# A change to a kernel

A Trainium2 kernel in Tile for eight cores. Each change is traced through the code before it is run; then its result is given, and at the end why.

## The inputs

From the reference program:

~~~python
D_MODEL = 1024
BATCH = 1
SEQ = 512
DEPTH = 2
CHUNK = 64
Q_BLOCK = 128
N_MIXERS = 2
N_CONV_LAYERS = (DEPTH + 1) // 2
N_ATTN_LAYERS = DEPTH // 2
CONV_WIDTH = 31
N_HEADS = 8
HEAD_DIM = D_MODEL // N_HEADS // 2
V_DIM = 2 * HEAD_DIM
N_GROUPS = 4
EXPERTS_PER_GROUP = 8
N_EXPERTS = N_GROUPS * EXPERTS_PER_GROUP
TOP_K = 2
D_EXPERT = D_MODEL // 2
ROW_BLOCK = 256
EPS = 1e-6
kernel_name = "hybrid_conv_diffattn_hmoe"
_drawn_inputs = setup_float32
def setup_float32(seed: int = 0) -> dict:
    key = jax.random.key(0)
    ks = iter(jax.random.split(key, 32))
    f32 = jnp.float32
    def nrm(shape, scale):
        return jax.random.normal(next(ks), shape, f32) * scale
    def gain(shape):
        return 1.0 + nrm(shape, 0.02)
    D, NC, NA = D_MODEL, N_CONV_LAYERS, N_ATTN_LAYERS
    return {
        "x": nrm((BATCH, SEQ, D), 1.0),
        "norm1_g": gain((DEPTH, D)),
        "norm2_g": gain((DEPTH, D)),
        "conv_w_in": nrm((NC, D, 2 * D), D ** -0.5),
        "conv_b_in": nrm((NC, 2 * D), 0.02),
        "conv_dw": nrm((NC, CONV_WIDTH, D), CONV_WIDTH ** -0.5),
        "conv_dw_b": nrm((NC, D), 0.02),
        "conv_ln_g": gain((NC, D)),
        "conv_ln_b": nrm((NC, D), 0.02),
        "conv_w_out": nrm((NC, D, D), D ** -0.5),
        "conv_b_out": nrm((NC, D), 0.02),
        "attn_w_qkv": nrm((NA, D, 3 * D), D ** -0.5),
        "attn_q_g": gain((NA, HEAD_DIM)),
        "attn_k_g": gain((NA, HEAD_DIM)),
        "attn_lq1": nrm((NA, HEAD_DIM), 0.1),
        "attn_lk1": nrm((NA, HEAD_DIM), 0.1),
        "attn_lq2": nrm((NA, HEAD_DIM), 0.1),
        "attn_lk2": nrm((NA, HEAD_DIM), 0.1),
        "attn_subln_g": gain((NA, V_DIM)),
        "attn_w_o": nrm((NA, D, D), D ** -0.5),
        "moe_w_grp": nrm((DEPTH, D, N_GROUPS), D ** -0.5),
        "moe_b_grp": nrm((DEPTH, N_GROUPS), 0.01),
        "moe_w_exp": nrm((DEPTH, D, N_EXPERTS), D ** -0.5),
        "moe_b_exp": nrm((DEPTH, N_EXPERTS), 0.01),
        "moe_w1": nrm((DEPTH, N_EXPERTS, D, D_EXPERT), D ** -0.5),
        "moe_w3": nrm((DEPTH, N_EXPERTS, D, D_EXPERT), D ** -0.5),
        "moe_w2": nrm((DEPTH, N_EXPERTS, D_EXPERT, D), D_EXPERT ** -0.5),
    }
def setup_float32(seed=0):
    import zlib
    import numpy as np
    out = dict(_drawn_inputs(seed))
    spreads = {}
    factors = {'attn_q_g': 4.045,
     'attn_k_g': 3.078,
     'attn_lq1': 5.234,
     'attn_subln_g': 2.832,
     'moe_b_grp': 8.0,
     'moe_b_exp': 3.95}
    for name, (base, spread) in spreads.items():
        noise = np.random.default_rng([zlib.crc32(name.encode()), seed]).standard_normal(out[name].shape)
        drawn = base * np.exp(spread * noise) if base else spread * noise
        out[name] = __import__('jax').numpy.asarray(drawn.astype(out[name].dtype))
    for name, factor in factors.items():
        out[name] = (out[name] * factor).astype(out[name].dtype)
    return out
def setup_inputs():
    return {k: jnp.asarray(v).astype(jnp.bfloat16) for k, v in setup_float32(0).items()}
~~~

## The kernel

This version passes the check below. Parts that the changes do not touch are left out, as marked.

~~~python
import math
import concourse.bass as bass
import concourse.tile as tile
from concourse import mybir
from concourse.kernels.custom_comms.mesh import (
    tile_mesh_allgather_device,
    tile_mesh_alltoall_device,
)
F32 = mybir.dt.float32
BF = mybir.dt.bfloat16
FH = mybir.dt.float16
I32 = mybir.dt.int32
AF = mybir.ActivationFunctionType
OP = mybir.AluOpType
AX = mybir.AxisListType
E8 = ("core_a", "core_b", "hbm")
GROUPS = [list(range(8))]
EPS = 1e-6
LAM_INIT = 0.8 - 0.6 * math.exp(-0.3)
ENGINES = [getattr(mybir.EngineType, n) for n in ("Pool", "Activation", "PE", "DVE", "SP")]
CW = 31
NDVE = 8
CAP = 64
D = 1024
K8 = 8
def input_shard_spec():
    return {
        "moe_w1": (None, E8, None, None),
        "moe_w3": (None, E8, None, None),
        "moe_w2": (None, E8, None, None),
        "conv_dw": (None, None, E8),
        "conv_dw_b": (None, E8),
    }
SET_EXP = "natural_log_exp_and_others"
SET_SILU = "silu_and_others"
SET_SIG = "sigmoid_and_others"
class Act:
    def __init__(self, tc):
        self.tc, self.nc = tc, tc.nc
        self.since, self.pre = [], None
    def _order(self, a, b):
        self.tc.add_manual_dep(
            a.ins,
            b.ins.name,
            mybir.DependencyInfo(mybir.DependencyClass.NoSync, mybir.DependencyReason.DATA),
            reason="activation table",
        )
    def table(self, name):
        i = self.nc.scalar.preload_act_table_set(name)
        for p in self.since + ([self.pre] if self.pre is not None else []):
            self._order(i, p)
        self.since, self.pre = [], i
    def fence(self):
        self.since, self.pre = [], None
    def _add(self, i):
        if self.pre is not None:
            self._order(i, self.pre)
        self.since.append(i)
        return i
    def activation(self, *a, **k):
        return self._add(self.nc.scalar.activation(*a, **k))
    def copy(self, *a, **k):
        return self._add(self.nc.scalar.copy(*a, **k))
class Kern:
    def __init__(self, tc, ins, outs):
        self.tc, self.nc, self.ins, self.out = tc, tc.nc, ins, outs[0]
        self.act = Act(tc)
        self.wq = []
    def ps(self, shape, dt=F32, name="p"):
        return self.psA.tile(shape, dt, tag="p", name=name)
    def pss(self, shape, dt=F32, name="s"):
        return self.psB.tile(shape, dt, tag="s", bufs=1, name=name)
    def rstd(self, out, ss, n):
        nc = self.nc
        lt = self.tmp.tile(list(out.shape), F32, tag="lnt%d" % out.free_size(), name="lnt")
        self.act.activation(lt[:], ss, AF.Ln, bias=self.eps[: out.shape[0], :], scale=1.0 / n)
        self.act.activation(out, lt[:], AF.Exp, scale=-0.5)
    def warm(self, src, n, after=None):
        for i in range(n):
            m = self.nc.tensor.matmul(self.wps[:, 0 : src.free_size()], self.ones128[:], src, start=True, stop=True)
            if after is not None:
                self.order(m, after)
    def order(self, a, b):
        self.tc.add_manual_dep(
            a.ins,
            b.ins.name,
            mybir.DependencyInfo(mybir.DependencyClass.NoSync, mybir.DependencyReason.DATA),
            reason="order",
        )
    def build(self):
        tc, nc, ins = self.tc, self.nc, self.ins
        from contextlib import ExitStack
        with ExitStack() as st:
            P = lambda name, bufs: st.enter_context(tc.sbuf_pool(name=name, bufs=bufs))
            self.const = P("const", 1)
            self.wpool = P("wpool", 4)
            self.big = P("big", 1)
            self.tmp = P("tmp", 2)
            self.psA = st.enter_context(tc.psum_pool(name="psA", bufs=6))
            self.psB = st.enter_context(tc.psum_pool(name="psB", bufs=1))
            self.wps = self.psB.tile([128, 512], F32, tag="warm", name="wps")
# ... lines 102 to 106 left out
    def setup(self):
        tc, nc, ins = self.tc, self.nc, self.ins
        c = self.const
        scr = self.wpool.tile([128, 12288], BF, tag="w", name="scr")
        self.x_all = scr[:, 0:4096].rearrange("p (a b) -> p a b", a=4)
        self.xT = scr[:, 4096:8192].rearrange("p (a b) -> p a b", a=8)
        self.wg = scr[:, 8192:12288].rearrange("p (i a b) -> p i a b", i=2, a=8)
        sa = self.big.tile([128, 4096], BF, tag="a8", bufs=1, name="sa")
        sb = self.big.tile([128, 4096], BF, tag="b8", bufs=1, name="sb")
        n = CW - 1 + 512
        self.u32 = sa[:, 0 : 2 * n].bitcast(F32)
        self.uhi, self.ulo = sa[:, 2 * n : 3 * n], sa[:, 3 * n : 4 * n]
        k84 = lambda ap: ap.rearrange("p (k t) -> p k t", k=8)
        self.shi, self.slo = k84(sa[:, 2304:2816]), k84(sa[:, 2816:3328])
        self.vs, self.vr = k84(sb[:, 0:1024].bitcast(F32)), k84(sb[:, 1024:2048].bitcast(F32))
        self.vh, self.sq = k84(sb[:, 2048:2560].bitcast(FH)), k84(sb[:, 2560:3072].bitcast(FH))
        self.junk = self.big.tile([128, 2, D], BF, tag="xg", name="junk")
        for t in range(4):
# ... lines 125 to 127 left out
        def ident(dt, name):
            t = c.tile([128, 128], dt, name=name)
            nc.gpsimd.memset(t[:], 1.0)
            nc.gpsimd.affine_select(
                out=t[:], in_=t[:], compare_op=OP.is_equal, fill=0.0, base=0, pattern=[[-1, 128]], channel_multiplier=1
            )
            return t
        self.ones128 = c.tile([128, 128], BF, name="ones128")
        nc.vector.memset(self.ones128[:], 1.0 / 128)
        self.zero = c.tile([128, 512], BF, name="zero")
        nc.vector.memset(self.zero[:], 0.0)
        self.warm(self.zero[:], 5)
        self.id_bf = ident(BF, "id_bf")
        rows = self.rows = c.tile([128, 128], BF, name="rows")
        rowb = self.rowb = c.tile([128, 128], BF, name="rowb")
        nc.vector.memset(rows[:], 0.0)
        nc.vector.memset(rowb[:], 0.0)
        r = lambda ap: ap.rearrange("(k p) -> k p", p=128)
        g = nc.gpsimd
        a = nc.scalar
        a.dma_start(out=rows[0:8, :], in_=r(ins["norm1_g"][0, :]))
        a.dma_start(out=rows[26:57, :], in_=ins["conv_dw"][0, :, :])
        a.dma_start(out=rows[57:58, :], in_=ins["conv_dw_b"][0:1, :])
        nc.sync.dma_start(out=rowb[24:25, :], in_=ins["conv_b_in"][0:1, bass.ds(pid * 128, 128)])
        nc.sync.dma_start(out=rowb[25:26, :], in_=ins["conv_b_in"][0:1, bass.ds(pid * 128 + 1024, 128)])
        self.id_f = ident(F32, "id_f")
        g.dma_start(out=rowb[8:16, :], in_=r(ins["conv_ln_g"][0, :]))
# ... lines 155 to 159 left out
        self.w_in = self.big.tile([128, K8, 256], BF, tag="Y", name="w_in")
# ... lines 161 to 164 left out
        self.xo = c.tile([128, 512], BF, name="xo")
# ... lines 166 to 170 left out
        self.w_out = self.big.tile([128, K8, D], BF, tag="wo", name="w_out")
        for k in range(K8):
            self.wload(self.w_out[:, k, :], ins["conv_w_out"][0, k * 128 : k * 128 + 128, :])
        def bc(vec, name):
            t = c.tile([128, 512], BF, name=name)
            for h in range(2):
                nc.gpsimd.dma_start(
                    out=t[h * 64 : h * 64 + 64, :],
                    in_=vec[:, h * 512 : h * 512 + 512].to_broadcast([64, 512]),
                )
            return t
# ... lines 182 to 185 left out
        for l in range(2):
            w = c.tile([128, K8, 36], BF, name="wr%d" % l)
            nc.gpsimd.dma_start(out=w[:, :, 0:4], in_=ins["moe_w_grp"][l].rearrange("(k p) n -> p k n", p=128))
            nc.gpsimd.dma_start(out=w[:, :, 4:36], in_=ins["moe_w_exp"][l].rearrange("(k p) n -> p k n", p=128))
            b = c.tile([128, 36], BF, name="br%d" % l)
            nc.gpsimd.dma_start(out=b[:, 0:4], in_=ins["moe_b_grp"][l : l + 1, :].to_broadcast([128, 4]))
            nc.gpsimd.dma_start(out=b[:, 4:36], in_=ins["moe_b_exp"][l : l + 1, :].to_broadcast([128, 32]))
            self.wr.append(w)
            self.br.append(b)
        lv = c.tile([128, 4, 64], BF, name="lv")
        for i, n in enumerate(["attn_lq1", "attn_lk1", "attn_lq2", "attn_lk2"]):
            nc.gpsimd.dma_start(out=lv[:, i, :], in_=ins[n][0:1, :].to_broadcast([128, 64]))
        self.lv = lv
        self.wqkv = c.tile([128, K8, 384], BF, name="wqkv")
        self.eps = c.tile([128, 1], F32, name="eps")
        nc.vector.memset(self.eps[:], EPS)
        self.mean_w = c.tile([128, 128], BF, name="mean_w")
        nc.vector.memset(self.mean_w[:], 1.0 / 1024)
        self.id_h = ident(FH, "id_h")
        self.ones_f = c.tile([128, 128], F32, name="ones_f")
        nc.vector.memset(self.ones_f[:], 1.0)
        self.msq_w = c.tile([128, 128], BF, name="msq_w")
        nc.vector.memset(self.msq_w[:], 0.25)
        self.pair = c.tile([128, 128], F32, name="pair")
# ... lines 210 to 213 left out
        self.E = c.tile([128, 64], BF, name="E")
        for p0 in (0, 64):
            nc.vector.tensor_copy(self.E[p0 : p0 + 64, :], idf[p0 : p0 + 64, p0 : p0 + 64])
        self.U = c.tile([128, 128], BF, name="U")
        self.ones0 = c.tile([128, 128], BF, name="ones0")
        nc.gpsimd.memset(self.U[:], 1.0)
        for h in range(2):
            s = self.U[:, h * 64 : h * 64 + 64]
            nc.gpsimd.affine_select(
                out=s, in_=s, compare_op=OP.is_ge, fill=0.0, base=-1, pattern=[[1, 64]], channel_multiplier=-1
            )
        nc.vector.memset(self.ones0[0:64, :], 1.0)
        nc.vector.memset(self.ones0[64:128, :], 0.0)
        self.blk64 = c.tile([128, 128], BF, name="blk64")
        nc.vector.memset(self.blk64[:], 0.0)
        for i in range(2):
            nc.vector.memset(self.blk64[i * 64 : i * 64 + 64, i * 64 : i * 64 + 64], 1.0 / 64)
        self.iota1 = c.tile([128, CAP], FH, name="iota1")
        nc.gpsimd.iota(self.iota1[:], [[1, CAP]], base=1, channel_multiplier=0, allow_small_or_imprecise_dtypes=True)
        self.mL = c.tile([128, 128], BF, name="mL")
        self.mR = c.tile([128, 64], BF, name="mR")
        nc.gpsimd.memset(self.mL[:], 0.0)
        for c0 in range(2):
            nc.gpsimd.memset(self.mL[c0 * 64 : c0 * 64 + 1, 0:64], 1.0)
        nc.gpsimd.memset(self.mR[:], -1e30)
    def wload(self, out, in_, after=None):
        i = self.nc.sync.dma_start(out=out, in_=in_)
        if after is not None:
            self.tc.add_manual_dep(
# ... lines 243 to 247 left out
        elif len(self.wq) >= 4:
            self.tc.add_manual_dep(
# ... lines 250 to 253 left out
            )
        self.wq.append(i)
    def load_experts(self, l):
        ins = self.ins
        res = []
        for e in range(4):
            w = self.wpool.tile([128, 12288], BF, tag="w", name="w%d%d" % (l, e))
            w1 = w[:, 0:4096].rearrange("p (k f) -> p k f", k=8)
            w3 = w[:, 4096:8192].rearrange("p (k f) -> p k f", k=8)
            w2 = w[:, 8192:12288].rearrange("p (k f) -> p k f", k=4)
            res.append((w1, w3, w2))
        def chunks():
            for e in range(4):
                for wt, n, step in zip(res[e], ("moe_w1", "moe_w3", "moe_w2"), (2, 2, 1)):
                    src = ins[n][l, e].rearrange("(k p) f -> p k f", p=128)
                    for k in range(0, wt.shape[1], step):
                        after = yield
                        self.wload(wt[:, k : k + step, :], src[:, k : k + step, :], after)
        it = chunks()
        next(it)
        return res, it
    def issue(self, it, n, after=None):
        for _ in range(n):
            try:
                it.send(after)
            except StopIteration:
                return
            after = None
    def conv(self):
        tc, nc, ins = self.tc, self.nc, self.ins
        c, tmp = self.const, self.tmp
# ... lines 285 to 293 left out
        cols = self.cols = c.tile([128, 128], F32, name="cols")
        nc.vector.tensor_copy(cols[:], tp[:])
        self.c_g1 = cols[:, 0:8]
        self.warm(self.zero[:], 4, lastt)
        tq = self.pss([128, 2, 128], BF, name="tq")
        for hh in range(2):
            for p0 in (0, 64):
                nc.tensor.transpose(tq[p0 : p0 + 64, hh, :], self.rows[:, hh * 64 : hh * 64 + 64], self.id_bf[:])
        NPE = CW - NDVE
        tap2 = c.tile([128, 2, NPE, 2], BF, name="tap2")
        nc.vector.tensor_copy(tap2[:], tq[:, :, 26 + NDVE : 26 + CW].unsqueeze(3).to_broadcast([128, 2, NPE, 2]))
        whi, wlo = self.wg[:, 0], self.wg[:, 1]
        for k in range(K8):
# ... lines 307 to 309 left out
            nc.vector.scalar_tensor_tensor(
                wlo[:, k, :], self.w_in[:, k, :], self.c_g1[:, k : k + 1], whi[:, k, :], op0=OP.mult, op1=OP.subtract
            )
        ss = c.tile([128, 4], F32, name="ssx")
        rs = c.tile([128, 4], F32, name="rsx")
# ... lines 315 to 321 left out
        for k in range(K8):
            if k == 4:
                prs = self.ps([128, 512], name="prs")
                rr4 = tmp.tile([128, 4, 128], F32, tag="f512", bufs=4, name="rr4")
# ... lines 326 to 335 left out
        self.dg = self.big.tile([128, 2 * NPE, 64], BF, tag="pp", name="dg")
# ... lines 337 to 344 left out
        colb = c.tile([128, 128], F32, name="colb")
# ... lines 346 to 348 left out
        self.qg = c.tile([128, 1], F32, name="qg")
        nc.vector.tensor_scalar(self.qg[:], colb[:, 58:59], 0.125, None, op0=OP.mult)
        self.kg = colb[:, 59:60]
        self.sg = c.tile([128, 1], F32, name="sg")
        nc.vector.tensor_scalar(self.sg[:], colb[:, 60:61], 1.0 - LAM_INIT, None, op0=OP.mult)
        rsb = tmp.tile([128, 512], F32, tag="f512", bufs=4, name="rsb")
# ... lines 355 to 357 left out
        gv = tmp.tile([128, 512], F32, tag="f512", bufs=4, name="gv")
        av = tmp.tile([128, 512], F32, tag="f512", bufs=4, name="av")
        sg = tmp.tile([128, 512], F32, tag="f512", bufs=4, name="sg")
        PAD = CW - 1
# ... lines 362 to 379 left out
        acc = tmp.tile([128, 512], F32, tag="f512", bufs=4, name="acc")
# ... lines 381 to 412 left out
        mean = tmp.tile([128, 64], F32, tag="mean", bufs=1, name="mean")
        nm2 = tmp.tile([128, 64], F32, tag="nm2", bufs=1, name="nm2")
        var = tmp.tile([128, 64], F32, tag="var", bufs=1, name="var")
        rl = tmp.tile([128, 64], F32, tag="rl", bufs=1, name="rl")
# ... lines 417 to 419 left out
        lt = tmp.tile([128, 64], F32, tag="lt64", bufs=1, name="lt64")
# ... lines 421 to 424 left out
        z = tmp.tile([128, 8, 64], F32, tag="f512", bufs=4, name="z")
# ... lines 426 to 429 left out
        s32 = tmp.tile([128, 8, 64], F32, tag="f512", bufs=4, name="s32")
        shi, slo = self.shi, self.slo
        py = self.ps([128, 512], name="py")
# ... lines 433 to 443 left out
        xb = tmp.tile([128, 512], F32, tag="f512", bufs=4, name="xb")
        nc.gpsimd.tensor_tensor(xb[:], self.xo[:], self.b_out[:], op=OP.add)
        self.xr = c.tile([128, 512], F32, name="xr")
# ... lines 447 to 465 left out
    def norm_own(self, g, name, lo=False):
        nc, tmp = self.nc, self.tmp
        ss = tmp.tile([128, 2], F32, tag="ss1", name="ss1")
        junk = tmp.tile([128, 512], BF, tag="junk5", bufs=1, name="junk5")
# ... lines 470 to 475 left out
        rs = tmp.tile([128, 1], F32, tag="rs1", name="rs1")
        self.rstd(rs[:], pt[:], D)
        h = tmp.tile([128, 512], FH, tag="hown", bufs=1, name=name)
# ... lines 479 to 481 left out
        h32 = tmp.tile([128, 512], F32, tag="f512", bufs=4, name="h32")
        nc.vector.scalar_tensor_tensor(h[:], self.xr[:], rs[:], g[:], op0=OP.mult, op1=OP.mult)
        nc.vector.scalar_tensor_tensor(h32[:], self.xr[:], rs[:], g[:], op0=OP.mult, op1=OP.mult)
        hl = tmp.tile([128, 512], FH, tag="hlo", bufs=1, name="hl")
        nc.vector.tensor_tensor(hl[:], h32[:], h[:], op=OP.subtract)
        return h, hl
    def own_T(self, h):
        nc = self.nc
        tp = self.ps([128, 4, 128], FH, name="tph")
        for j in range(4):
            nc.tensor.transpose(tp[:, j, :], h[:, j * 128 : j * 128 + 128], self.id_h[:])
        hT = self.tmp.tile([128, 4, 128], FH, tag="hTo", bufs=1, name="hTo")
        nc.vector.tensor_copy(hT[:], tp[:])
        return hT
    def route(self, l, hs):
        nc, tmp = self.nc, self.tmp
        T = lambda n, w=1: tmp.tile([128, w], F32, tag=n, name=n, bufs=1)
        pl = self.pss([128, 36], name="pl")
        for i, h in enumerate(hs):
# ... lines 501 to 503 left out
            hd = tmp.tile([128, 8, 64], FH, tag="hd", bufs=2, name="hd")
            for d in range(2):
                ot, it = hd[:, d * 4 : d * 4 + 4, :], tp[:, :, d * 64 : d * 64 + 64]
                if d:
                    self.act.copy(ot, it)
                else:
                    nc.vector.tensor_copy(ot, it)
            for k in range(8):
                for d in range(2):
                    nc.tensor.matmul(
# ... lines 514 to 517 left out
                        stop=k == 7 and i == len(hs) - 1,
                        skip_group_check=True,
                    )
        self.warm(hd[:].rearrange("p k t -> p (k t)"), 9)
        lg = T("lg", 36)
        nc.vector.tensor_tensor(lg[:], pl[:], self.br[l][:], op=OP.add)
        gm, ngm = T("gm"), T("ngm")
        nc.vector.reduce_max(gm[:], lg[:, 0:4], axis=AX.X)
        nc.vector.tensor_scalar(ngm[:], gm[:], -1.0, None, op0=OP.mult)
        ge, gs = T("ge", 4), T("gs")
        self.act.activation(ge[:], lg[:, 0:4], AF.Exp, bias=ngm[:], accum_out=gs[:])
        pen = T("pen", 4)
        nc.vector.tensor_scalar(pen[:], lg[:, 0:4], gm[:], 1e30, op0=OP.is_ge, op1=OP.mult)
        ml = T("ml", 32)
        nc.vector.scalar_tensor_tensor(
            ml[:].rearrange("p (g e) -> p g e", g=4),
            pen[:].unsqueeze(2).to_broadcast([128, 4, 8]),
            -1e30,
            lg[:, 4:36].rearrange("p (g e) -> p g e", g=4),
            op0=OP.add,
            op1=OP.add,
        )
        m8 = T("m8", 8)
        nc.vector.max(m8[:], ml[:])
        nm1 = T("nm1")
        nc.vector.tensor_scalar(nm1[:], m8[:, 0:1], -1.0, None, op0=OP.mult)
# ... lines 544 to 546 left out
        nc.vector.scalar_tensor_tensor(
            exm[:], ml[:], m8[:, 1:2], ex[:], op0=OP.is_ge, op1=OP.mult, accum_out=sm[:]
        )
        den, rden = T("den"), T("rden")
        nc.vector.tensor_tensor(den[:], sm[:], gs[:], op=OP.mult)
        nc.vector.reciprocal(rden[:], den[:])
        gates = T("gates", 32)
        nc.vector.tensor_scalar(gates[:], exm[:], rden[:], None, op0=OP.mult)
        return gates
    def onehot(self, pos2, n, name):
        nc = self.nc
        P = self.big.tile([128, n, CAP], FH, tag="pp", name="P" + name)
        step = n // 2
        for i in range(0, n, step):
            self.last_eq = nc.vector.tensor_tensor(
                P[:, i : i + step, :].rearrange("p n (a b) -> p n a b", b=2),
                pos2[:, i : i + step, :].unsqueeze(2).to_broadcast([128, step, CAP // 2, 2]),
                self.iota1[:].rearrange("p (a b) -> p a b", b=2).unsqueeze(1).to_broadcast([128, step, CAP // 2, 2]),
                op=OP.is_equal,
            )
        return P
    def moe(self, l):
        tc, nc, ins = self.tc, self.nc, self.ins
        c, tmp = self.const, self.tmp
# ... lines 571 to 573 left out
        else:
            W = self.W1
        h, hl = self.norm_own(self.g2[l], "h2", lo=l == 0)
        hall = self.big.tile([128, 8, 512], FH, tag="a8", bufs=1, name="hall")
        tile_mesh_allgather_device(tc, hall[:], h[:], "R p f -> S p R f", replica_groups=GROUPS)
        gates = self.route(l, [h] if hl is None else [h, hl])
        gr = tmp.tile([128, 8, 4], F32, tag="gr", bufs=1, name="gr")
        tile_mesh_alltoall_device(tc, gr[:], gates[:].rearrange("p (s e) -> p s e", s=8), replica_groups=GROUPS, stream="gates")
        self.act.table(SET_SILU)
        m = tmp.tile([128, 8, 4], BF, tag="m", bufs=1, name="m")
        nc.vector.tensor_scalar(m[:], gr[:], 0.0, None, op0=OP.is_gt)
        pp = self.pss([128, 8, 4], name="pp")
        nc.tensor.matmul(pp[:], self.U[:], m[:], start=True, stop=False, skip_group_check=True)
        for s in range(1, 8):
            nc.tensor.matmul(
                pp[:, s:8, :], self.ones0[:], m[:, 0 : 8 - s, :], start=False, stop=s == 7, skip_group_check=True
            )
        posm = tmp.tile([128, 32], F32, tag="posm", bufs=1, name="posm")
        pos2 = tmp.tile([128, 32, 2], FH, tag="pos2", bufs=1, name="pos2")
        flat = lambda t: t[:].rearrange("p r e -> p (r e)")
        nc.vector.scalar_tensor_tensor(posm[:], flat(pp), 1.0, flat(m), op0=OP.add, op1=OP.mult)
        nc.vector.tensor_copy(pos2[:], posm[:].unsqueeze(2).to_broadcast([128, 32, 2]))
        P = self.onehot(pos2, 32, "m")
        gate = self.last_eq
        grh = tmp.tile([64, 8, 4], FH, tag="grh", bufs=1, name="grh")
        nc.vector.tensor_copy(grh[:], gr[0:64, :, :])
        pn = self.pss([128, 4], name="pn")
        for r in range(8):
            nc.tensor.matmul(pn[:], self.ones0[:], m[:, r, :], start=r == 0, stop=r == 7)
        cf = tmp.tile([1, 12], F32, tag="cf", bufs=1, name="cf")
        ci = tmp.tile([1, 5], I32, tag="ci", bufs=1, name="ci")
        cmpj = tmp.tile([1, 4, 7], F32, tag="cmpj", bufs=1, name="cmpj")
        thr = self.thr
        nc.vector.tensor_tensor(
            cmpj[:], pn[0:1, :].unsqueeze(2).to_broadcast([1, 4, 7]), thr[:].unsqueeze(1).to_broadcast([1, 4, 7]), op=OP.is_gt
        )
        nc.vector.reduce_sum(cf[:, 0:4], cmpj[:], axis=AX.X)
        nc.vector.reduce_sum(cf[:, 5:6], cf[:, 0:4], axis=AX.X)
        nc.vector.tensor_scalar(cf[:, 6:7], cf[:, 5:6], 1.0, 5.0, op0=OP.is_gt, op1=OP.mult)
        nc.vector.scalar_tensor_tensor(
            cf[:, 8:12], cf[:, 0:4], 1.0, self.iota1[0:1, 0:4], op0=OP.mult, op1=OP.mult, accum_out=cf[:, 7:8]
        )
        nc.vector.tensor_scalar(cf[:, 4:5], cf[:, 7:8], cf[:, 6:7], 5.0, op0=OP.max, op1=OP.min)
        nc.vector.tensor_copy(ci[:], cf[:, 0:5])
        P4 = P[:].rearrange("p (r e) c -> p r (e c)", e=4)
        xg = self.big.tile([128, 8, 4, CAP], FH, tag="xg", name="xg")
        self.gather(hall, P4, 4, xg)
        if l == 0:
            wq = ins["attn_w_qkv"][0].rearrange("(k p) n -> p k n", p=128)
            for a in range(3):
                self.wload(
                    self.wqkv[:, :, a * 128 : a * 128 + 128],
                    wq[:, :, bass.ds(self.pid * 128 + a * 1024, 128)],
                    after=gate if a == 0 else None,
                )
            self.w_o = self.big.tile([128, K8, D], BF, tag="wo", name="w_o")
            for k in range(K8):
                self.wload(self.w_o[:, k, :], ins["attn_w_o"][0, k * 128 : k * 128 + 128, :])
        GT = self.big.tile([128, 2, 8, 64], FH, tag="GT", name="GT")
        gps = self.pss([128, 2, 4], name="gps")
        gsl = tmp.tile([128, 2], F32, tag="gsl", bufs=1, name="gsl")
        Y = self.big.tile([128, 2, D], BF, tag="Y", name="Y")
        for ep in range(2):
            hid = []
            for e in (2 * ep, 2 * ep + 1):
                hid.append(self.ffn_in(W[e], lambda k, e=e: xg[:, k, e, :]))
                if e == 2:
                    case = nc.values_load(ci[0:1, 4:5], min_val=0, max_val=5)
                    tc.switch_hint({en: case for en in ENGINES}, 6, label="rounds%d" % l)
            pair = lambda r: P4[0:64, r, ep * 128 : ep * 128 + 128]
            tp = self.ps([128, 8, 64], FH, name="tpg")
            for r in range(8):
                nc.tensor.transpose(tp[:, r, :], pair(r), self.id_h[0:64, 0:64])
                nc.tensor.matmul(
                    gps[:, ep, :], pair(r), grh[:, r, :], start=r == 0, stop=r == 7, skip_group_check=True
                )
            nc.vector.tensor_copy(GT[:, ep, :, :], tp[:])
            for i in range(2):
                sl = slice(i * 64, i * 64 + 64)
                nc.vector.tensor_copy(gsl[sl, ep : ep + 1], gps[sl, ep, 2 * ep + i : 2 * ep + i + 1])
            yp = [self.ps([128, 512], name="yp%d" % h2) for h2 in range(2)]
            for f in range(4):
                for h2 in range(2):
                    for i in range(2):
                        nc.tensor.matmul(
                            yp[h2][i * 64 : i * 64 + 64, :],
                            hid[i][:, f, :],
                            W[2 * ep + i][2][:, f, h2 * 512 : h2 * 512 + 512],
                            start=f == 0,
                            stop=f == 3,
                            skip_group_check=True,
                        )
            g1 = gsl[:, ep : ep + 1]
            nc.vector.tensor_scalar(Y[:, ep, 0:512], yp[0][:], g1, None, op0=OP.mult)
            self.act.activation(Y[:, ep, 512:1024], yp[1][:], AF.Copy, scale=g1)
        part = self.big.tile([128, 8, 512], BF, tag="b8", bufs=1, name="part")
        self.act.fence()
        for arm in tc.Switch(case, 6, hint="rounds%d" % l):
            extra = None
            if 1 <= arm <= 4:
                extra = self.extra_round(W, arm - 1, posm, grh, hall)
            self.combine(GT, Y, extra, part)
            self.warm(part[:, 7, :], 6)
            if arm == 5:
                for e in range(4):
                    nv = nc.values_load(ci[0:1, e : e + 1], min_val=0, max_val=7)
                    with tc.For_i(0, nv, 1) as _:
                        self.combine(None, None, self.extra_round(W, e, posm, grh, hall), part)
        self.act.fence()
        if l == 0:
            one = tmp.tile([1, 1], F32, tag="one", bufs=1, name="one")
            self.act.copy(one[:], part[0:1, 0, 0:1])
            self.act.table(SET_EXP)
        recv = self.big.tile([128, 8, 512], BF, tag="a8", bufs=1, name="recv")
        nh = 2
        w = 512 // nh
        for c0 in range(nh):
            cs = slice(c0 * w, c0 * w + w)
            tile_mesh_alltoall_device(
                tc, recv[:, :, cs], part[:, :, cs], replica_groups=GROUPS, stream="sum%d" % c0
            )
        for c0 in range(nh):
# ... lines 696 to 699 left out
            if l == 0:
                i = nc.vector.tensor_tensor(self.xr[:, cs], self.xr[:, cs], pr[:], op=OP.add)
                if c0 == 1:
                    self.W1, self.it1 = self.load_experts(1)
                    self.issue(self.it1, 3, i)
                    self.warm(recv[:, 7, :], 2)
            else:
                self.finish(c0, w, pr)
    def gather(self, hall, P, ne, xg):
        nc = self.nc
        n = ne * CAP
        for j in range(4):
            pgs = [self.ps([128, n], name="pgt%d" % h2) for h2 in range(2)]
            for r in range(8):
                for h2 in range(2):
                    sl = slice(h2 * 64, h2 * 64 + 64)
                    nc.tensor.matmul(
                        pgs[h2][:],
                        hall[sl, r, j * 128 : j * 128 + 128],
                        P[sl, r, :],
                        start=r == 0,
                        stop=r == 7,
                    )
            nc.vector.tensor_copy(xg[:, j, :, :].rearrange("p e c -> p (e c)"), pgs[0][:])
            self.act.copy(xg[:, 4 + j, :, :].rearrange("p e c -> p (e c)"), pgs[1][:])
    def ffn_in(self, We, xk):
        nc, tmp = self.nc, self.tmp
        w1, w3, _ = We
        pf = self.ps([128, 2, 4, CAP], name="pf")
        for i, w in enumerate((w1, w3)):
            for f in range(4):
                for k in range(8):
                    nc.tensor.matmul(
                        pf[:, i, f, :],
                        w[:, k, f * 128 : f * 128 + 128],
                        xk(k),
                        start=k == 0,
                        stop=k == 7,
                        skip_group_check=True,
                    )
        sl = tmp.tile([128, 4, CAP], F32, tag="sl", name="sl")
        self.act.activation(sl[:], pf[:, 0, :, :], AF.Silu)
        hid = tmp.tile([128, 4, CAP], BF, tag="hid", bufs=4, name="hid")
        nc.vector.tensor_tensor(hid[:], sl[:], pf[:, 1, :, :], op=OP.mult)
        return hid
    def extra_round(self, W, e, posm, grh, hall):
        nc, tmp = self.nc, self.tmp
        pe = posm[:].rearrange("p (r e) -> p r e", e=4)[:, :, e]
        nc.vector.tensor_scalar(pe, pe, -float(CAP), None, op0=OP.add)
        pos2 = tmp.tile([128, 8, 2], FH, tag="posx", bufs=1, name="posx")
        nc.vector.tensor_copy(pos2[:], pe.unsqueeze(2).to_broadcast([128, 8, 2]))
        P = self.onehot(pos2, 8, "x")
        xg = self.big.tile([128, 8, 1, CAP], FH, tag="xg", name="xgx")
        self.gather(hall, P, 1, xg)
        hid = self.ffn_in(W[e], lambda k: xg[:, k, 0, :])
        GT = tmp.tile([128, 8, 64], FH, tag="GTx", bufs=1, name="GTx")
        nc.gpsimd.memset(GT[64:128], 0.0)
        tp = self.ps([64, 8, 64], FH, name="tpgx")
        gps = self.pss([64, 1], name="gpsx")
        for r in range(8):
            nc.tensor.transpose(tp[:, r, :], P[0:64, r, :], self.id_h[0:64, 0:64])
            nc.tensor.matmul(gps[:], P[0:64, r, :], grh[:, r, e : e + 1], start=r == 0, stop=r == 7, skip_group_check=True)
        nc.vector.tensor_copy(GT[0:64], tp[:])
        g1 = tmp.tile([64, 1], F32, tag="gslx", bufs=1, name="gslx")
        nc.vector.tensor_copy(g1[:], gps[:])
        Y = tmp.tile([128, D], BF, tag="Yx", bufs=1, name="Yx")
        nc.gpsimd.memset(Y[64:128], 0.0)
        for h2 in range(2):
            yp = self.ps([64, 512], name="ypx")
            for f in range(4):
                nc.tensor.matmul(
                    yp[:], hid[:, f, :], W[e][2][:, f, h2 * 512 : h2 * 512 + 512], start=f == 0, stop=f == 3
                )
            if h2:
                self.act.activation(Y[0:64, 512:1024], yp[:], AF.Copy, scale=g1[:])
            else:
                nc.vector.tensor_scalar(Y[0:64, 0:512], yp[:], g1[:], None, op0=OP.mult)
        return GT, Y
    def combine(self, GT, Y, extra, part):
        nc = self.nc
        ops = []
        if GT is None:
            ops.append((None, None))
        else:
            ops += [(GT[:, ep], Y[:, ep]) for ep in range(2)]
        if extra is not None:
            ops.append((extra[0], extra[1]))
        for s in range(8):
            po = self.ps([128, 512], name="po")
            for i, (g, y) in enumerate(ops):
                st = dict(start=i == 0, stop=i == len(ops) - 1, skip_group_check=True)
                if g is None:
                    nc.tensor.matmul(po[:], self.id_bf[:], part[:, s, :], **st)
                    continue
                for h2 in range(2):
                    nc.tensor.matmul(
                        po[h2 * 64 : h2 * 64 + 64, :], g[:, s, :], y[:, h2 * 512 : h2 * 512 + 512], **st
                    )
            if s % 2:
                self.act.copy(part[:, s, :], po[:])
            else:
                nc.vector.tensor_copy(part[:, s, :], po[:])
    def attn(self):
        tc, nc, ins = self.tc, self.nc, self.ins
        c, tmp = self.const, self.tmp
        T = lambda n, w=1: tmp.tile([128, w], F32, tag=n, name=n)
        lp = tmp.tile([128, 64], F32, tag="lp", name="lp")
        ls = T("ls", 2)
        for i in range(2):
            nc.vector.scalar_tensor_tensor(
                lp[:], self.lv[:, 2 * i, :], 1.0, self.lv[:, 2 * i + 1, :], op0=OP.mult, op1=OP.mult, accum_out=ls[:, i : i + 1]
            )
        le = T("le", 2)
        self.act.activation(le[:], ls[:], AF.Exp)
        nlam = T("nlam")
        nc.vector.tensor_tensor(nlam[:], le[:, 1:2], le[:, 0:1], op=OP.subtract)
        nc.vector.tensor_scalar(nlam[:], nlam[:], -LAM_INIT, None, op0=OP.add)
        h, _ = self.norm_own(self.g1, "h1")
        hT = self.own_T(h)
        self.warm(hT[:].rearrange("p j t -> p (j t)"), 12)
        hTa = self.big.tile([128, 8, 4, 2, 64], FH, tag="a8", bufs=1, name="hTa")
        tile_mesh_allgather_device(
# ... lines 822 to 827 left out
        qT = c.tile([128, 512], FH, name="qT")
        kT = c.tile([128, 512], FH, name="kT")
        v = c.tile([128, 4, 128], FH, name="v")
        pk = self.ps([128, 512], name="pk")
        pq = self.ps([128, 512], name="pq")
        sk = tmp.tile([128, 512], BF, tag="sqq", name="sk")
        sq = tmp.tile([128, 512], BF, tag="sqq", name="sq")
        first = None
        def mm(p, a, k):
            return nc.tensor.matmul(
                p[:],
                self.wqkv[:, k, a * 128 : a * 128 + 128],
                hTa[:, :, k % 4, k // 4, :],
                start=k == 0,
                stop=k == 7,
                skip_group_check=True,
            )
        def norm(p, sqs, dst, g, cs):
            n = cs.stop - cs.start
            pss = self.ps([128, n], name="pssq")
            nc.tensor.matmul(pss[:], self.blk64[:], sqs[:, cs], start=True, stop=True)
            rq = tmp.tile([128, n], F32, tag="f512", bufs=4, name="rq")
            self.act.activation(rq[:], pss[:], AF.Ln, bias=self.eps[:])
            self.act.activation(rq[:], rq[:], AF.Exp, scale=-0.5)
            nc.vector.scalar_tensor_tensor(dst[:, cs], p[:, cs], g, rq[:], op0=OP.mult, op1=OP.mult)
# ... lines 853 to 877 left out
        osend = self.big.tile([128, 8, 64], FH, tag="os", name="osend")
        def scores(b):
            n = 128 * (b + 1)
            pr = []
            for cc in range(2):
# ... lines 883 to 892 left out
                p = tmp.tile([128, 512], FH, tag="p%d" % cc, name="p%d" % cc)
# ... lines 894 to 897 left out
        def mix(b, pr):
            dws = []
            for cc, (p, rsum) in enumerate(pr):
                w = T("w%d" % cc)
                nc.vector.reciprocal(w[:], rsum[:])
                dw = tmp.tile([128, 128], FH, tag="dw%d" % cc, name="dw%d" % cc)
# ... lines 904 to 919 left out
            aT = tmp.tile([128, 4, 128], FH, tag="aT", name="aT")
# ... lines 921 to 925 left out
        def av(b, aT):
            po = self.ps([128, 128], name="poa")
            for i in range(b + 1):
                nc.tensor.matmul(po[:], v[:, i, :], aT[:, i, :], start=i == 0, stop=i == b)
            return po
        def subln(b, po):
            so = tmp.tile([128, 128], BF, tag="so", name="so")
            self.act.activation(so[:], po[:], AF.Square)
            pso = self.pss([128, 128], name="pso")
            nc.tensor.matmul(pso[:], self.ones128[:], so[:], start=True, stop=True)
            ro = tmp.tile([128, 128], F32, tag="ro", name="ro")
            self.act.activation(ro[:], pso[:], AF.Ln, bias=self.eps[:])
            self.act.activation(ro[:], ro[:], AF.Exp, scale=-0.5)
            nc.vector.scalar_tensor_tensor(
                osend[:, 2 * b : 2 * b + 2, :].rearrange("p s t -> p (s t)"), po[:], self.sg[:], ro[:], op0=OP.mult, op1=OP.mult
            )
# ... lines 942 to 958 left out
        orecv = self.big.tile([128, 8, 64], FH, tag="or", name="orecv")
        tile_mesh_alltoall_device(tc, orecv[:], osend[:], replica_groups=GROUPS)
        self.warm(osend[:].rearrange("p s t -> p (s t)"), 7)
        py = self.ps([128, 512], name="pyo")
# ... lines 963 to 966 left out
    def finish(self, c0, w, pr):
        tc, nc = self.tc, self.nc
        cs = slice(c0 * w, c0 * w + w)
        xo = self.tmp.tile([128, w], BF, tag="xout", bufs=2, name="xout%d" % c0)
        nc.vector.tensor_tensor(xo[:], self.xr[:, cs], pr[:], op=OP.add)
        if c0 == 0:
            self.xa = self.big.tile([128, 2, 8, 256], BF, tag="wo", name="xa")
# ... lines 974 to 980 left out
def kernel(tc: tile.TileContext, ins: dict, outs: list) -> None:
    nc = tc.nc
    k = Kern(tc, ins, outs)
    with tc.sbuf_pool(name="thr", bufs=1) as tp:
        k.thr = tp.tile([1, 7], F32, name="thr")
        nc.gpsimd.iota(k.thr[:], [[CAP, 7]], base=CAP, channel_multiplier=0, allow_small_or_imprecise_dtypes=True)
        k.build()
~~~

## The check

Each version is built for the chip and then run in the instruction-level simulator with its race detector on. The run must end, and the outputs must be finite and agree with the reference within bounds. A version can fail by a data race, a semaphore race, a deadlock, NaN or inf, wrong values, a read of memory that it has not written, or a refusal by the build. The simulator fills memory that was never written with NaN and refuses most reads of bytes that still belong to an earlier tile. Tile gives a tile its slot at its first write; tiles of one tag take their slots in the order in which the code first writes them, while other ready work may be reordered; a deadlock over slots is found when the kernel is built.

## Change 1, to the kernel above

~~~diff
--- before.py
+++ after.py
@@ -93,7 +93,6 @@
         with ExitStack() as st:
             P = lambda name, bufs: st.enter_context(tc.sbuf_pool(name=name, bufs=bufs))
             self.const = P("const", 1)
-            self.wpool = P("wpool", 4)
             self.big = P("big", 1)
             self.tmp = P("tmp", 2)
             self.psA = st.enter_context(tc.psum_pool(name="psA", bufs=6))
@@ -107,7 +106,8 @@
     def setup(self):
         tc, nc, ins = self.tc, self.nc, self.ins
         c = self.const
-        scr = self.wpool.tile([128, 12288], BF, tag="w", name="scr")
+        self.wall = self.big.tile([128, 4, 12288], BF, tag="w", name="wall")
+        scr = self.wall[:, 3, :]
         self.x_all = scr[:, 0:4096].rearrange("p (a b) -> p a b", a=4)
         self.xT = scr[:, 4096:8192].rearrange("p (a b) -> p a b", a=8)
         self.wg = scr[:, 8192:12288].rearrange("p (i a b) -> p i a b", i=2, a=8)
@@ -230,6 +230,10 @@
             nc.vector.memset(self.blk64[i * 64 : i * 64 + 64, i * 64 : i * 64 + 64], 1.0 / 64)
         self.iota1 = c.tile([128, CAP], FH, name="iota1")
         nc.gpsimd.iota(self.iota1[:], [[1, CAP]], base=1, channel_multiplier=0, allow_small_or_imprecise_dtypes=True)
+        self.GTx = c.tile([128, 8, 64], FH, name="GTx")
+        self.Yx = c.tile([128, D], BF, name="Yx")
+        nc.gpsimd.memset(self.GTx[64:128], 0.0)
+        nc.gpsimd.memset(self.Yx[64:128], 0.0)
         self.mL = c.tile([128, 128], BF, name="mL")
         self.mR = c.tile([128, 64], BF, name="mR")
         nc.gpsimd.memset(self.mL[:], 0.0)
@@ -257,7 +261,7 @@
         ins = self.ins
         res = []
         for e in range(4):
-            w = self.wpool.tile([128, 12288], BF, tag="w", name="w%d%d" % (l, e))
+            w = self.wall[:, e, :]
             w1 = w[:, 0:4096].rearrange("p (k f) -> p k f", k=8)
             w3 = w[:, 4096:8192].rearrange("p (k f) -> p k f", k=8)
             w2 = w[:, 8192:12288].rearrange("p (k f) -> p k f", k=4)
@@ -553,9 +557,9 @@
         gates = T("gates", 32)
         nc.vector.tensor_scalar(gates[:], exm[:], rden[:], None, op0=OP.mult)
         return gates
-    def onehot(self, pos2, n, name):
-        nc = self.nc
-        P = self.big.tile([128, n, CAP], FH, tag="pp", name="P" + name)
+    def onehot(self, pos2, n, name, tag="pp"):
+        nc, tmp = self.nc, self.tmp
+        P = (self.big if tag == "pp" else tmp).tile([128, n, CAP], FH, tag=tag, name="P" + name)
         step = n // 2
         for i in range(0, n, step):
             self.last_eq = nc.vector.tensor_tensor(
@@ -600,21 +604,24 @@
         pn = self.pss([128, 4], name="pn")
         for r in range(8):
             nc.tensor.matmul(pn[:], self.ones0[:], m[:, r, :], start=r == 0, stop=r == 7)
-        cf = tmp.tile([1, 12], F32, tag="cf", bufs=1, name="cf")
-        ci = tmp.tile([1, 5], I32, tag="ci", bufs=1, name="ci")
+        R = lambda n, w=4: tmp.tile([1, w], F32, tag=n, bufs=1, name=n)
+        ci = tmp.tile([1, 6], I32, tag="ci", bufs=1, name="ci")
         cmpj = tmp.tile([1, 4, 7], F32, tag="cmpj", bufs=1, name="cmpj")
-        thr = self.thr
+        thr, iota = self.thr, self.iota1[0:1, 0:4]
         nc.vector.tensor_tensor(
             cmpj[:], pn[0:1, :].unsqueeze(2).to_broadcast([1, 4, 7]), thr[:].unsqueeze(1).to_broadcast([1, 4, 7]), op=OP.is_gt
         )
-        nc.vector.reduce_sum(cf[:, 0:4], cmpj[:], axis=AX.X)
-        nc.vector.reduce_sum(cf[:, 5:6], cf[:, 0:4], axis=AX.X)
-        nc.vector.tensor_scalar(cf[:, 6:7], cf[:, 5:6], 1.0, 5.0, op0=OP.is_gt, op1=OP.mult)
-        nc.vector.scalar_tensor_tensor(
-            cf[:, 8:12], cf[:, 0:4], 1.0, self.iota1[0:1, 0:4], op0=OP.mult, op1=OP.mult, accum_out=cf[:, 7:8]
-        )
-        nc.vector.tensor_scalar(cf[:, 4:5], cf[:, 7:8], cf[:, 6:7], 5.0, op0=OP.max, op1=OP.min)
-        nc.vector.tensor_copy(ci[:], cf[:, 0:5])
+        nv, key, km, sel, rest, cf = R("nv"), R("key"), R("km", 1), R("sel"), R("rest"), R("cf", 6)
+        nc.vector.reduce_sum(nv[:], cmpj[:], axis=AX.X)
+        nc.vector.reduce_sum(cf[:, 4:5], nv[:], axis=AX.X)
+        nc.vector.scalar_tensor_tensor(key[:], nv[:], 8.0, iota, op0=OP.mult, op1=OP.add)
+        nc.vector.reduce_max(km[:], key[:], axis=AX.X)
+        nc.vector.tensor_scalar(sel[:], key[:], km[:], None, op0=OP.is_equal)
+        nc.vector.scalar_tensor_tensor(rest[:], sel[:], 1.0, iota, op0=OP.mult, op1=OP.mult, accum_out=km[:])
+        nc.vector.tensor_scalar(cf[:, 5:6], km[:], -1.0, None, op0=OP.add)
+        nc.vector.tensor_tensor(rest[:], nv[:], sel[:], op=OP.subtract)
+        nc.vector.tensor_scalar(cf[:, 0:4], rest[:], 0.0, None, op0=OP.max)
+        nc.vector.tensor_copy(ci[:], cf[:])
         P4 = P[:].rearrange("p (r e) c -> p r (e c)", e=4)
         xg = self.big.tile([128, 8, 4, CAP], FH, tag="xg", name="xg")
         self.gather(hall, P4, 4, xg)
@@ -634,12 +641,16 @@
         gsl = tmp.tile([128, 2], F32, tag="gsl", bufs=1, name="gsl")
         Y = self.big.tile([128, 2, D], BF, tag="Y", name="Y")
         for ep in range(2):
+            if ep == 1:
+                rounds = nc.values_load(ci[0:1, 4:5], min_val=0, max_val=28)
+                self.act.fence()
+                with tc.If(rounds > 0, preferred_fallthrough_block=True):
+                    e1 = nc.values_load(ci[0:1, 5:6], min_val=0, max_val=3)
+                    self.extra_round(e1, posm, grh, hall)
+                self.act.fence()
             hid = []
             for e in (2 * ep, 2 * ep + 1):
                 hid.append(self.ffn_in(W[e], lambda k, e=e: xg[:, k, e, :]))
-                if e == 2:
-                    case = nc.values_load(ci[0:1, 4:5], min_val=0, max_val=5)
-                    tc.switch_hint({en: case for en in ENGINES}, 6, label="rounds%d" % l)
             pair = lambda r: P4[0:64, r, ep * 128 : ep * 128 + 128]
             tp = self.ps([128, 8, 64], FH, name="tpg")
             for r in range(8):
@@ -668,18 +679,18 @@
             self.act.activation(Y[:, ep, 512:1024], yp[1][:], AF.Copy, scale=g1)
         part = self.big.tile([128, 8, 512], BF, tag="b8", bufs=1, name="part")
         self.act.fence()
-        for arm in tc.Switch(case, 6, hint="rounds%d" % l):
-            extra = None
-            if 1 <= arm <= 4:
-                extra = self.extra_round(W, arm - 1, posm, grh, hall)
-            self.combine(GT, Y, extra, part)
-            self.warm(part[:, 7, :], 6)
-            if arm == 5:
+        with tc.If(rounds > 0, preferred_fallthrough_block=False) as more:
+            self.combine(GT, Y, True, part)
+            with tc.If(rounds > 1):
                 for e in range(4):
                     nv = nc.values_load(ci[0:1, e : e + 1], min_val=0, max_val=7)
                     with tc.For_i(0, nv, 1) as _:
-                        self.combine(None, None, self.extra_round(W, e, posm, grh, hall), part)
+                        self.extra_round(e, posm, grh, hall)
+                        self.combine(None, None, True, part)
+        with more.Else():
+            self.combine(GT, Y, False, part)
         self.act.fence()
+        self.warm(part[:, 7, :], 6)
         if l == 0:
             one = tmp.tile([1, 1], F32, tag="one", bufs=1, name="one")
             self.act.copy(one[:], part[0:1, 0, 0:1])
@@ -742,39 +753,38 @@
         hid = tmp.tile([128, 4, CAP], BF, tag="hid", bufs=4, name="hid")
         nc.vector.tensor_tensor(hid[:], sl[:], pf[:, 1, :, :], op=OP.mult)
         return hid
-    def extra_round(self, W, e, posm, grh, hall):
+    def extra_round(self, e, posm, grh, hall):
         nc, tmp = self.nc, self.tmp
-        pe = posm[:].rearrange("p (r e) -> p r e", e=4)[:, :, e]
+        pe = posm[:].rearrange("p (r e) -> p r e", e=4)[:, :, bass.ds(e, 1)]
         nc.vector.tensor_scalar(pe, pe, -float(CAP), None, op0=OP.add)
+        W = self.wall[:, bass.ds(e, 1), :]
+        w13 = W[:, :, 0:8192].rearrange("p o (i k f) -> p (o i) k f", i=2, k=8)
+        w2 = W[:, :, 8192:12288].rearrange("p o (k f) -> p (o k) f", k=4)
         pos2 = tmp.tile([128, 8, 2], FH, tag="posx", bufs=1, name="posx")
-        nc.vector.tensor_copy(pos2[:], pe.unsqueeze(2).to_broadcast([128, 8, 2]))
-        P = self.onehot(pos2, 8, "x")
-        xg = self.big.tile([128, 8, 1, CAP], FH, tag="xg", name="xgx")
+        nc.vector.tensor_copy(pos2[:], pe.to_broadcast([128, 8, 2]))
+        P = self.onehot(pos2, 8, "x", "p0")
+        xg = tmp.tile([128, 8, 1, CAP], FH, tag="p1", name="xgx")
         self.gather(hall, P, 1, xg)
-        hid = self.ffn_in(W[e], lambda k: xg[:, k, 0, :])
-        GT = tmp.tile([128, 8, 64], FH, tag="GTx", bufs=1, name="GTx")
-        nc.gpsimd.memset(GT[64:128], 0.0)
+        hid = self.ffn_in((w13[:, 0], w13[:, 1], None), lambda k: xg[:, k, 0, :])
+        GT, Y = self.GTx, self.Yx
         tp = self.ps([64, 8, 64], FH, name="tpgx")
         gps = self.pss([64, 1], name="gpsx")
         for r in range(8):
             nc.tensor.transpose(tp[:, r, :], P[0:64, r, :], self.id_h[0:64, 0:64])
-            nc.tensor.matmul(gps[:], P[0:64, r, :], grh[:, r, e : e + 1], start=r == 0, stop=r == 7, skip_group_check=True)
+            nc.tensor.matmul(gps[:], P[0:64, r, :], grh[:, r, bass.ds(e, 1)], start=r == 0, stop=r == 7, skip_group_check=True)
         nc.vector.tensor_copy(GT[0:64], tp[:])
         g1 = tmp.tile([64, 1], F32, tag="gslx", bufs=1, name="gslx")
         nc.vector.tensor_copy(g1[:], gps[:])
-        Y = tmp.tile([128, D], BF, tag="Yx", bufs=1, name="Yx")
-        nc.gpsimd.memset(Y[64:128], 0.0)
         for h2 in range(2):
             yp = self.ps([64, 512], name="ypx")
             for f in range(4):
                 nc.tensor.matmul(
-                    yp[:], hid[:, f, :], W[e][2][:, f, h2 * 512 : h2 * 512 + 512], start=f == 0, stop=f == 3
+                    yp[:], hid[:, f, :], w2[:, f, h2 * 512 : h2 * 512 + 512], start=f == 0, stop=f == 3
                 )
             if h2:
                 self.act.activation(Y[0:64, 512:1024], yp[:], AF.Copy, scale=g1[:])
             else:
                 nc.vector.tensor_scalar(Y[0:64, 0:512], yp[:], g1[:], None, op0=OP.mult)
-        return GT, Y
     def combine(self, GT, Y, extra, part):
         nc = self.nc
         ops = []
@@ -782,8 +792,8 @@
             ops.append((None, None))
         else:
             ops += [(GT[:, ep], Y[:, ep]) for ep in range(2)]
-        if extra is not None:
-            ops.append((extra[0], extra[1]))
+        if extra:
+            ops.append((self.GTx, self.Yx))
         for s in range(8):
             po = self.ps([128, 512], name="po")
             for i, (g, y) in enumerate(ops):
~~~

### Trace

1. The diff in order.
   - build: pool `wpool` (4 slots of tag "w") is removed.
   - setup: `self.wall` [128, 4, 12288] BF is one tile in `big`, and `scr` becomes `wall[:, 3, :]`.
   - setup: `GTx` and `Yx` move to `const`. Rows 64:128 are zeroed once.
   - load_experts: `w` becomes `self.wall[:, e, :]`.
   - onehot: takes a tag; any tag but "pp" uses `tmp`.
   - moe counts: new [1, 4] tiles `nv`, `key`, `sel`, `rest`, plus `km` [1, 1], `cf` [1, 6] and `ci` [1, 6].
   - moe loop: an `If(rounds > 0)` with `extra_round(e1, ...)` is placed at the top of `ep == 1`; the switch hint goes.
   - moe tail: `Switch` becomes If/Else with a nested If and loops; one `warm` follows.
   - extra_round: runtime index `bass.ds(e, 1)` on `posm`, `wall` and `grh`; tags "p0" and "p1"; results go to `self.GTx` and `self.Yx`.
   - combine: `extra` becomes a boolean.

2. Space. `wpool` held 4 × 12288 × 2 = 98304 bytes per partition, and `wall` holds 4 × 24576 = 98304. `GTx` (1024 bytes) and `Yx` (2048) had one slot each in `tmp` and have one now in `const`. `P` [128, 8, 64] FH is 1024 bytes, as is `xgx`; tags "p0" and "p1" already hold [128, 512] FH, also 1024 bytes. Growth is a few small rows, so space closes.

3. Can expert 3's weights overwrite `scr` while `x_all`, `xT` or `wg` is being read? Formerly slot reuse separated the tiles. Now both are ranges of one tile, and Tile records WAR against earlier readers of those bytes. A layer-1 load of `wall[:, e]` likewise waits for layer-0 reads, including runtime-indexed reads in code order before it. That is ordered.

4. Counts, tried with nv = (0, 2, 1, 0). `key = 8*nv + iota` gives (1, 18, 11, 4), `km` = 18, `sel` = (0, 1, 0, 0). The accumulated `km` is then 2, and `cf[5]` = 1, a zero-based expert. `rest` = (0, 1, 1, 0) and `cf[4]` = 3. The extra round takes expert 1 once, and the nested loops take one more of expert 1 and one of expert 2: three in all. For nv all zero, `key` = (1, 2, 3, 4), `sel` picks the last, `rest` = -1 there, and `max` 0 restores 0; `rounds` = 0 skips everything. For one round, `rest` is all 0 and `rounds > 1` is false. All six columns of `cf` are written before the copy to `ci`. Largest sum is 28, matching `max_val=28`. The values agree with the old arms.

5. Operands of the runtime index. `pe` is [128, 8, 1], and `pe.to_broadcast([128, 8, 2])` suits `pos2`. `w13` splits 8192 into 2 × 8 × 512, so `w13[:, 0]` is w1 and `w13[:, 1]` is w3 in load order; `w2` is 4 × 1024. The partition dimension stays dim 0. `grh[:, r, bass.ds(e, 1)]` is [64, 1]. Shapes fit.

6. Is `GTx` or `Yx` read unwritten? Rows 0:64 are written by the copy of `tp` and by both halves of `Y`, rows 64:128 by the memsets. `combine(..., True, ...)` runs only under `rounds > 0`, where the same condition ran `extra_round`. In a loop, `extra_round` precedes `combine`. Covered.

7. Which outer tiles are live while the new If runs? Before, `extra_round` ran after both `ep` trips; now it runs between them. Tag "pp": outer `P` is still needed by `pair(r)` of `ep == 1`; the new "p0" avoids it. Tag "xg": outer `xg` is still needed by `ffn_in` of experts 2 and 3; the new "p1" avoids it. Tag "hid" has four slots and the hids of trip 0 are already consumed. Tag "p" in PSUM has six slots, and the tiles of trip 0 (`pf`, `tpg`, two `yp`) are all evacuated by instructions before the If. These four close.

8. Tag "s" in PSUM remains. `pss` is `self.psB.tile(shape, dt, tag="s", bufs=1, name=name)`: one slot. Outer `gps = self.pss([128, 2, 4], name="gps")` is first written in trip 0 by `gps[:, ep, :]` at r = 0, and takes the slot. Its later accessors are trip 0's seven further matmuls (r = 1 to 7) and two `gsl` copies, then trip 1's eight matmuls into `gps[:, 1, :]` and two more `gsl` copies. Its release depends on all of them.

9. Does anything in the If ask for that slot? Yes: `gps = self.pss([64, 1], name="gpsx")`, first written by the r = 0 matmul on `P[0:64, r, :]`. So at trip 1 the sequence is: slot held by `gps`; the If body's `gpsx` needs it; the last uses of `gps` stand after the If in code. `gpsx` waits for trip 1's `gsl` copies, and those follow the block that contains `gpsx`.

10. Could trip 1's `gps` uses be moved ahead of the If, freeing the slot? By data they need only `P4` and `grh`, both ready. The interleaved transposes into `tpg` need a "p" slot whose first write comes after those of the If body, but the `gps` matmuls themselves do not. The If is scheduled as one discrete unit, and work after it belongs to the code following that unit; the printed code asks for no hoist. The fences on both sides drop only activation-table dependencies and do not touch this. Hoisting is the only escape, and nothing printed brings it about.

11. Is the skip path safe when `rounds` is 0? The slot is assigned when the kernel is built, for both paths, so a run-time condition does not avoid step 9.

12. Remaining tail. The second If comes after trip 1, where `gps` is dead; its loops take "s", "p0" and "p1" freely. `self.warm(part[:, 7, :], 6)` follows both arms, which both write `part`. `GTx` is rewritten only after its `combine` reads, ordered by Tile.

13. Weighing. Counts, shapes, weight storage and zero rows hold. The fault met first is at build: `gps` holds the single "s" bank across the new If while `gpsx` inside it needs the same bank, a cycle over slots. The remaining doubt is whether the scheduler lifts trip 1's ready `gps` work over the If. The forecast is a deadlock found by the build.

Verdict before the run: it deadlocks (chance of passing: 22 in 100).

### Result

The version passed the check.

## Why change 1 passed

A near version was refused by the build:

~~~text
ValueError: Not enough space for pool "tmp" with 34 kb per partition, max_allocated=0 in MemoryType.SB. There was 32.28125 kb per partition left
Pool allocated at kernel.py:121
~~~

From that version to this one:

~~~diff
--- before.py
+++ after.py
@@ -559,6 +559,6 @@
         return gates
     def onehot(self, pos2, n, name, tag="pp"):
-        nc = self.nc
-        P = self.big.tile([128, n, CAP], FH, tag=tag, name="P" + name)
+        nc, tmp = self.nc, self.tmp
+        P = (self.big if tag == "pp" else tmp).tile([128, n, CAP], FH, tag=tag, name="P" + name)
         step = n // 2
         for i in range(0, n, step):
@@ -763,6 +763,6 @@
         pos2 = tmp.tile([128, 8, 2], FH, tag="posx", bufs=1, name="posx")
         nc.vector.tensor_copy(pos2[:], pe.to_broadcast([128, 8, 2]))
-        P = self.onehot(pos2, 8, "x", "ppx")
-        xg = self.big.tile([128, 8, 1, CAP], FH, tag="xgx", name="xgx")
+        P = self.onehot(pos2, 8, "x", "p0")
+        xg = tmp.tile([128, 8, 1, CAP], FH, tag="p1", name="xgx")
         self.gather(hall, P, 1, xg)
         hid = self.ffn_in((w13[:, 0], w13[:, 1], None), lambda k: xg[:, k, 0, :])
~~~

Two places could have broken. The first is space. The near version kept the extra round's two buffers in `big` under tags of their own, `"ppx"` and `"xgx"`. Each holds 8 × 64 × 2 = 1024 bytes per partition, 2 KiB together. The message gives 34 kb wanted by `tmp` against 32.28125 left, a lack of 1.71875. The differing lines use `tmp` with tags `"p0"` and `"p1"`, which `scores` already gives [128, 512] FH tiles of 1024 bytes, so `tmp` does not grow and `big` gives back 2 KiB. By that arithmetic 0.28125 kb remains.

The second is the single slot of tag "s". `gps` is first written in trip 0 and used again in trip 1, while `gpsx` inside the new `If` wants the slot. No printed data dependence makes trip 1's `gps` work wait for the `If`: its matmuls read `pair(r)` and `grh`, and the extra round writes neither, because its one-hot matrix goes to "p0". The `gsl` copies need only `gps`. That work can therefore run first and release the slot, so no cycle is forced. The rule is the stated one that other ready work may be reordered. That the scheduler did exactly this is likely; no printed schedule shows it. The pass does show that the build found no deadlock.

On a chip. No chip run of this version is shown, and a pass in the simulator leaves that open.

The trace in hindsight. Step 10 went wrong. It saw that trip 1's `gps` matmuls have their data ready and need no "p" slot, then dismissed the escape with "the printed code asks for no hoist". It assumed that code order pins work behind an `If`. Treating the `If` as one unit forbids interleaving with its inside; it does not by itself forbid running later ready work before the unit. The order rule covers first writes within a tag, and `gps` is first written before `gpsx`. Drawing the edges from `pair(r)`, `grh` and the `gsl` copies would have shown no path back to the `If`. Step 9's "those follow the block" carries the same error, and step 13's "a cycle over slots" rests on it.

Step 2 closed space on "Growth is a few small rows". Its observation that "p0" and "p1" already hold 1024 bytes was the deciding one, but the total was never formed and the remainder is only 0.28125 kb. Step 7 lists one `pf` for trip 0; `ffn_in` runs twice there, so five "p" tiles, still within six.

To carry over. When a block that needs a one-slot tag is placed between two uses of the tile holding it, follow the data and slot edges of the later uses: a deadlock needs a path from the block back to them, and code order alone is not one. When temporary buffers are added to a nearly full SBUF, check whether their tags already have slots of that size.
